# A change to a kernel

A Trainium2 kernel in raw Bass. Each change is traced through the code before it is run; then its result is given, and at the end why.

## The inputs

From the reference program:

~~~python
D_MODEL = 1024
BATCH = 1
SEQ = 1024
DEPTH = 1
DEC_BATCH = 1
DEC_SEQ = 32
PAST_LEN = 512
CHUNK = 64
EPS = 1e-6
GLA_HEADS = 4
GLA_DK = D_MODEL // 8
GLA_DV = D_MODEL // 4
GLA_LOWRANK = 16
GLA_TAU = 16.0
GLA_BLOCK = 16
DIFF_HEADS = 8
DIFF_HD = D_MODEL // (2 * DIFF_HEADS)
DIFF_VD = 2 * DIFF_HD
ROPE_THETA = 10000.0
Q_BLOCK = 128
PEER_HEADS = 8
PEER_NKEYS = 128
PEER_NEXPERTS = PEER_NKEYS * PEER_NKEYS
PEER_DKEY = 256
PEER_TOPK = 16
PEER_BLOCK = 256
GLA_QK_W = GLA_HEADS * GLA_DK
GLA_V_W = GLA_HEADS * GLA_DV
DIFF_QK_W = DIFF_HEADS * 2 * DIFF_HD
DIFF_V_W = DIFF_HEADS * DIFF_VD
IN_SIZES = (GLA_QK_W, GLA_QK_W, GLA_V_W, GLA_V_W, GLA_LOWRANK, DIFF_QK_W, DIFF_QK_W, DIFF_V_W, 2 * D_MODEL)
IN_WIDTH = 2 * GLA_QK_W + 2 * GLA_V_W + GLA_LOWRANK + 2 * DIFF_QK_W + DIFF_V_W + 2 * D_MODEL
kernel_name = 'hybrid_gla_diffattn_peer_stream_step'
F32 = jnp.float32
~~~

The reference program's inputs, by name, type and shape:

~~~text
x_prompt: float32 [1, 1024, 1024]
x_sample: float32 [1, 32, 1024]
c_prompt: float32 [1, 1024]
c_sample: float32 [1, 1024]
cache_k: float32 [1, 1, 512, 8, 128]
cache_v: float32 [1, 1, 512, 8, 128]
state_gla: float32 [1, 1, 4, 128, 256]
norm1_gain: float32 [1, 1024]
norm2_gain: float32 [1, 1024]
w_mod: float32 [1, 1024, 6144]
b_mod: float32 [1, 6144]
w_in: float32 [1, 1024, 8208]
w_alpha: float32 [1, 16, 512]
b_alpha: float32 [1, 512]
gla_gain: float32 [1, 256]
w_gla_out: float32 [1, 1024, 1024]
q_gain: float32 [1, 2, 64]
k_gain: float32 [1, 2, 64]
lam_q1: float32 [1, 64]
lam_k1: float32 [1, 64]
lam_q2: float32 [1, 64]
lam_k2: float32 [1, 64]
diff_gain: float32 [1, 128]
w_diff_out: float32 [1, 1024, 1024]
w_out: float32 [1, 1024, 1024]
w_pq: float32 [1, 1024, 2048]
sub_keys1: float32 [1, 128, 128]
sub_keys2: float32 [1, 128, 128]
peer_u: float32 [1, 16384, 1024]
peer_v: float32 [1, 16384, 1024]
~~~

## The kernel

This version passes the check below. Parts that the changes do not touch are left out, as marked.

~~~python
import concourse.bass as bass
from concourse import mybir
from contextlib import ExitStack
F32 = mybir.dt.float32
U32 = mybir.dt.uint32
ACT = mybir.ActivationFunctionType
ALU = mybir.AluOpType
AX = mybir.AxisListType
D = 1024
P = 128
KC = D // P
SEQ, DEC = 1024, 32
# ... lines 13 to 21 left out
BANK = 512
CH = 256
# ... lines 24 to 32 left out
FIRST = [g[0] for g in GROUPS]
# ... lines 34 to 51 left out
CONSTS = (("ident", P), ("causal", P), ("gla_gain", GDV), ("qk_gain", 2 * P), ("cos", (NT + 1) * HD // 2), ("sin", (NT + 1) * HD // 2),
          ("diff_gain", VD), ("w_low", KC * GLR), ("b_alpha", GH), ("sub", 2 * NKEY), ("lam", 4 * HD), ("stack", T),
# ... lines 54 to 77 left out
def weight_order(g):
# ... lines 79 to 90 left out
    for m in range(4):
        names += [("ga", m), ("go", m), ("gb", m), ("do", m)]
# ... lines 93 to 207 left out
def attend_costs(g):
    units, plan = ATTEND[g][:2]
    out = []
    for p in plan:
        c = 1.0
        if p["score"] is not None:
            keys = key_count(GROUPS[g][units[p["score"]][1]])
            c += 0.8 + 0.0035 * keys if keys <= BANK else 0.005 * keys
# ... lines 216 to 276 left out
        before = [("weigh", b - 1)] if b else []
# ... lines 278 to 286 left out
def trunk(nc, d):
# ... lines 288 to 291 left out
    def take(key, among):
        b = among[turn[0] % len(among)]
        turn[0] += 1
        sessions[key] = (b, counts[b])
        counts[b] += 1
        return sessions[key]
    used = []
    with ExitStack() as ctx:
# ... lines 300 to 309 left out
        at, consts = 0, {}
        for name, size in CONSTS:
            consts[name] = cst[:, at:at + size]
            at += size
        ident, causal, gla_gain = consts["ident"], consts["causal"], consts["gla_gain"]
        gains = consts["qk_gain"].rearrange("p (a c) -> p a c", a=2)
        cos, sin = (consts[n].rearrange("p (t c) -> p t c", c=HD // 2) for n in ("cos", "sin"))
        diff_gain, wl = consts["diff_gain"], consts["w_low"].rearrange("p (k c) -> p k c", k=KC)
        ba, subT = consts["b_alpha"], consts["sub"].rearrange("p (i n) -> p i n", i=2)
        lamv = consts["lam"].rearrange("p (a c) -> p a c", a=4)
        stack, half, iota = consts["stack"], consts["half"].rearrange("p (c t) -> p c t", c=2), consts["iota"]
# ... lines 321 to 326 left out
        W = [sb(f"w{i}", [P, KC * CH]) for i in range(NW)]
# ... lines 328 to 338 left out
        vst = area(2048, VBUF * CH, VBUF)
        rsq, rxa, rxb = area(7936, CH), area(9216, CH), area(9472, CH)
        ry, tab = area(9728, 6 * CH, 3, 2), area(11264, 2 * 2 * P, 2, 2)
# ... lines 342 to 348 left out
        prob, mixT = area(6144, 4 * SEQ, 2, 2), area(10240, 2 * BANK, 2)
# ... lines 350 to 379 left out
        partial = sb("rt_partial", [P, BANK])
# ... lines 381 to 383 left out
        mbias = ring[RING - 1][:, 0:6 * CH].rearrange("p (m c) -> p m c", c=CH)
        mrow = ring[RING - 1][:, 6 * CH:8 * CH].rearrange("p (m c) -> p m c", c=CH)
        mgain = ring[RING - 2][:, 0:2 * CH].rearrange("p (m c) -> p m c", c=CH)
        k_first = ring[RING - 3][:, 0:D].rearrange("p (h t) -> p h t", h=DH)
        v_first = ring[RING - 3][:, D:2 * D].rearrange("p (h c) -> p h c", h=DH)
        pair = [ctx.enter_context(nc.psum_tensor(f"pair{m}", [P, 2 * BANK], F32)) for m in range(2)]
        single = [ctx.enter_context(nc.psum_tensor(f"bank{b}", [P, BANK], F32)) for b in (4, 5)]
        bank = [pair[b // 2][:, b % 2 * BANK:(b % 2 + 1) * BANK] for b in range(4)] + [s[:] for s in single]
        acc = [ctx.enter_context(nc.psum_tensor(f"rt_acc{u}", [P, BANK], F32)) for u in range(2)]
        ALL = list(range(6))
        const_in, filled, act_step, dve_step = sem("const_in"), sem("filled"), sem("act_step"), sem("dve_step")
        w_in = [sem(f"w_in{i}") for i in range(NW)]
        bank_made = [sem(f"bank_made{b}") for b in range(6)]
        bank_free = [sem(f"bank_free{b}") for b in range(6)]
        bias_in, c_in, c_ready, md_part, md_row = sems("md", "bias_in c_in c_ready part row")
        late_made, late_free, kv_first = sem("md_late_made"), sem("md_late_free"), sem("at_first_in")
        md_out = [sem(f"md_out{i}") for i in range(2)]
        lam_ready, lam_exp, lam_done = sems("lam", "ready exp done")
        x_in = [sem(f"n_x_in{i}") for i in range(2)]
        n_squared, n_rstd, n_scaled = sems("n", "squared rstd scaled")
        rp_squared, rp_summed, rp_rstd, rp_summit, rp_scaled = sems("rp", "squared summed rstd rotated scaled")
        kr_out = [sem(f"rp_kr_out{i}") for i in range(3)]
        kt_out = [sem(f"rp_kt_out{i}") for i in range(KBUF)]
        v_out = [sem(f"dv_out{i}") for i in range(VBUF)]
        la_logged, la_ready = sems("la", "logged ready")
        gl_blocked, gl_decays, gl_keyed, gl_squared, gl_rstd, gl_tanh, gl_gated = sems(
            "gl", "blocked decays keyed squared rstd tanh gated")
        st_in, st_out = sems("st", "in out")
        at_scored, at_maxed, at_exped = ([sem(f"at_{n}{m}") for m in range(2)] for n in ("scored", "maxed", "exped"))
        at_mixed, at_turned, at_copied, at_applied, at_rescaled, at_summed, at_rooted, at_gained = sems(
            "at", "mixed turned copied applied rescaled summed rooted gained")
        mg_tanh, mg_done = sems("mg", "tanh done")
        x1_in, gate_in, scale_in, shift_in = sems("mx", "x1_in gate_in scale_in shift_in")
        mx_squared, mx_rstd, mx_shifted, x1_out = sems("mx", "squared rstd shifted x1_out")
        h2_out = [sem(f"mx_h2_out{i}") for i in range(2)]
        gate2_in, idx_ready, shifted, exped, prob_ready = sems("rt", "gate2_in idx_ready shifted exped prob_ready")
        dotted, gelued, weighted, added, copied, folded, gated2, y_ready = sems(
            "rt", "dotted gelued weighted added copied folded gated2 y_ready")
        rt_step = sem("rt_step")
        idx_in, prob_in, tokens_in, rows_in, y_out = ([sem(f"rt_{n}{u}") for u in range(2)]
                                                      for n in ("idx_in", "prob_in", "tokens_in", "rows_in", "y_out"))
        spread = sem("rt_spread")
        slot_in = [sem(f"rt_slot_in{s}", True) for s in range(RING)]
        block = ctx.enter_context(nc.Block())
        def places(g):
            return [(ti, t, ti * P, width(t)) for ti, t in enumerate(GROUPS[g])]
        def gla_units(g, last):
            return [(ti, t, ti * P, width(t), j) for ti, t in enumerate(GROUPS[g]) if (t == NT) == bool(last) for j in range(2)]
        def gla_base(g, p, last):
            n = len(GROUPS[g])
            return 4 * FIRST[g] + p * 2 * n + (len(gla_units(g, 0)) if last else 0)
        def y_place(kind, g, i):
            return g * 8 + (0 if kind == "dk" else 4) + i
        def rows_stored(j):
            return sum(len(GROUPS[i // 8]) for i in range(j % 3, j + 1, 3) if i % 8 < 4)
        def values_stored(g, i):
            return (4 * (FIRST[g] + len(GROUPS[g])) + VBUF - 1 - i) // VBUF
        def scale_of(g):
            return scale2 if NT in GROUPS[g] else gate1[:, 1, :]
        def sig_of(u):
            return sig[:, u // 4 % 2, u % 2, :]
        kv_done = []
        for g in range(NG):
            last = {}
            for k, row in enumerate(ATTEND[g][1]):
                if row["score"] is not None:
                    last[kv_load_of(g, row["score"])] = k
                if row["apply"] is not None:
                    m = kv_load_of(g, row["apply"][0]) + kv_lag(g)
                    last[m] = max(k, last.get(m, k))
            kv_done.append({k: [m for m in sorted(last) if last[m] == k] for k in set(last.values())})
        session_of, last_turn, out_session = {}, {}, {}
        for g in range(NG):
            for row in ATTEND[g][1]:
                out_session.update({(g, h): s for h, s in row["out"]})
                if row["turn"] is not None:
                    x, first, last, G, s = row["turn"]
                    session_of[G] = s
                    last_turn[g, x] = (G, s)
        @block.tensor
        def _(pe):
            pe.wait_ge(const_in, 32)
            pe.wait_ge(filled, FILLS)
            def weights(name):
# ... lines 468 to 473 stand in the diff
                if late:
                    dst, n = acc[part_ % 2], part_ - 2
                    if u == 0 and part_ > 3:
                        pe.wait_ge(late_free, part_ - 3)
                elif u == 0:
                    b, n = take(("mod", part_), ALL)
                    pe.wait_ge(bank_free[b], n)
                    pe.wait_ge(c_ready, 1)
                if not late:
                    b, n = sessions["mod", part_]
                    dst = bank[b]
                for kk in range(2):
                    for q in range(4):
                        mm = nc.tensor.matmul(dst[q * 32:(q + 1) * 32, 0:CH], c_pad[:, 2 * u + kk, :],
                                              wt[:, (kk * 4 + q) * CH:(kk * 4 + q + 1) * CH],
                                              start=(u == 0 and kk == 0), stop=(u == 3 and kk == 1))
                if u == 3 and late:
                    mm.then_inc(late_made, 1)
                    released[0, "mod", part_, u] = (late_made, n + 1)
                elif u == 3:
                    mm.then_inc(bank_made[b], 1)
                    released[0, "mod", part_, u] = (bank_made[b], n + 1)
                else:
                    mm.then_inc(md_part, 1)
                    released[0, "mod", part_, u] = (md_part, part_ * 3 + u + 1)
            def modcol(part_):
                b, n = take(("modcol", part_), ALL)
                pe.wait_ge(bank_free[b], n)
                pe.wait_ge(md_row, part_ + 1)
                for j in range(2):
                    tr = nc.tensor.transpose(bank[b][:, j * P:(j + 1) * P], mrow[:, part_, j * P:(j + 1) * P], ident)
                tr.then_inc(bank_made[b], 1)
            def norm(g, k):
                if not 0 <= k - 1 < len(GROUPS[g]):
                    return
                ti, t, c0, n = places(g)[k - 1]
                pe.wait_ge(n_scaled, t + 1)
                for i in range(2):
                    b, before = take(("n", t, i), ALL)
                    pe.wait_ge(bank_free[b], before)
                    for kk in range(4):
                        c = (4 * i + kk) * P
                        tr = nc.tensor.transpose(bank[b][:, kk * P:kk * P + n], nx[0:n, t % 2, c:c + P], ident[0:n, 0:n])
                    tr.then_inc(bank_made[b], 1)
            def tokens(key, wt, ti, src, among):
                c0, n = ti * P, width(GROUPS[key[1]][ti])
                b, before = take(key, among)
                pe.wait_ge(bank_free[b], before)
                for k in range(KC):
                    mm = nc.tensor.matmul(bank[b][0:n, 0:CH], src[:, k, c0:c0 + n], wt[:, k * CH:(k + 1) * CH],
                                          start=(k == 0), stop=(k == KC - 1))
                mm.then_inc(bank_made[b], 1)
                return bank_made[b], before + 1
            def channels(key, wt, j, src):
                n = columns(key[1])
                b, before = take(key, ALL)
                pe.wait_ge(bank_free[b], before)
                for k in range(KC):
                    mm = nc.tensor.matmul(bank[b][:, 0:n], wt[:, k * CH + j * P:k * CH + (j + 1) * P], src[:, k, 0:n],
                                          start=(k == 0), stop=(k == KC - 1))
                mm.then_inc(bank_made[b], 1)
                return bank_made[b], before + 1
            def rotary(kind, g, n):
                nt = len(GROUPS[g])
                among = ALL
                if kind == "dk" and n == 0:
                    for t in GROUPS[g]:
                        for i in range(2):
                            b, before = sessions["n", t, i]
                            pe.wait_ge(bank_free[b], before + 1)
                if n < 4 * nt:
                    i, ti = n // nt, n % nt
                    at_end = tokens((kind, g, i, ti), weights((g, kind, i)), ti, hT, among)
                    released[g, kind, i] = at_end
                if n >= 4 and (n - 4) % nt == nt - 1 and (n - 4) // nt < 4:
                    i = (n - 4) // nt
                    j3 = y_place(kind, g, i)
                    pe.wait_ge(rp_scaled, j3 + 1)
                    for j in range(2):
                        b, before = take((kind + "T", g, i, j), among)
                        pe.wait_ge(bank_free[b], before)
                        for ti, t, c0, m in places(g):
                            tr = nc.tensor.transpose(bank[b][:, c0:c0 + m], ry[0:m, j3 % 3, ti, j * P:(j + 1) * P], ident[0:m, 0:m])
                        tr.then_inc(bank_made[b], 1)
            def dv(g, n):
                nt = len(GROUPS[g])
                if n < 4 * nt:
                    i, ti = n // nt, n % nt
                    released[g, "dv", i] = tokens(("dv", g, i, ti), weights((g, "dv", i)), ti, hT, ALL)
            def gla_qk(kind, g, p, j):
                released[g, kind, p] = channels((kind, g, p, j), weights((g, kind, p)), j, hT)
            def la(g, p, j):
                n = columns(g)
                if j == 0:
                    if p == 1:
                        return
                    b, before = take(("low", g), ALL)
                    pe.wait_ge(bank_free[b], before)
                    for k in range(KC):
                        mm = nc.tensor.matmul(bank[b][0:GLR, 0:n], wl[:, k, :], hT[:, k, 0:n], start=(k == 0), stop=(k == KC - 1))
                    mm.then_inc(bank_made[b], 1)
                    return
                b, before = sessions["low", g]
                pe.wait_ge(bank_free[b], before + 1)
                h = 2 * p + j - 1
                b, before = take(("la", g, p, j - 1), ALL)
                pe.wait_ge(bank_free[b], before)
                nc.tensor.matmul(bank[b][:, 0:n], wa[:, h * GDK:(h + 1) * GDK], lowT[0:GLR, 0:n],
                                 start=True, stop=True).then_inc(bank_made[b], 1)
            def gla_v(g, p, i):
                nt = len(GROUPS[g])
                if i < 2 * nt:
                    j, ti = i // nt, i % nt
                    released[g, "gv", 2 * p + j] = tokens(("gv", g, p, j, ti), weights((g, "gv", 2 * p + j)), ti, hT, ALL)
            def gla(g, p, last, k):
                units, base = gla_units(g, last), gla_base(g, p, last)
                if 0 <= k - 2 < len(units):
# ... lines 591 to 596 stand in the diff
                    pe.wait_ge(bank_free[b], before + 1)
                    if x >= 2:
                        b, before = sessions["kv", g, p, units[x - 2][1], units[x - 2][4]]
                        pe.wait_ge(bank_free[b], before + 1)
                    if x < 2 and t == NT:
                        pe.wait_ge(st_in, 16 * (p + 1))
                    v = gv[0:n, ti, j * GDV:(j + 1) * GDV]
                    bo, before = take(("go", g, p, t, j), [(2, 5, 4)[(base + x) % 3]])
                    pe.wait_ge(bank_free[bo], before)
                    nc.tensor.matmul(bank[bo][0:n, 0:GDV], attn[0:n, x % 2, 0:n], v, start=True, stop=False)
                    nc.tensor.matmul(bank[bo][0:n, 0:GDV], q_cum[:, x % 2, 0:n], s, start=False, stop=True).then_inc(bank_made[bo], 1)
                    b, before = sessions["kt", g, p, t, j]
                    pe.wait_ge(bank_free[b], before + 1)
                    b, before = take(("kv", g, p, t, j), [3])
                    pe.wait_ge(bank_free[b], before)
                    nc.tensor.matmul(bank[b][:, 0:GDV], k_tok[0:n, x % 2, :], v, start=True, stop=True).then_inc(bank_made[b], 1)
                if 0 <= k - 1 < len(units):
                    x = k - 1
# ... lines 615 to 620 stand in the diff
                                              e_blk[:, x % 2, i * GBLK:(i + 1) * GBLK], start=True, stop=True)
                    mm.then_inc(bank_made[b], 1)
                    b, before = take(("kt", g, p, t, j), [1])
                    pe.wait_ge(bank_free[b], before)
                    nc.tensor.transpose(bank[b][0:n, 0:P], e_end[:, x % 2, 0:n], ident).then_inc(bank_made[b], 1)
            def gla_gate(g, p, i):
                nt = len(GROUPS[g])
                if i < 2 * nt:
                    j, ti = i // nt, i % nt
                    released[g, "gr", 2 * p + j] = tokens(("gr", g, p, j, ti), weights((g, "gr", 2 * p + j)), ti, hT, ALL)
                if nt <= i - 2 < 2 * nt:
                    ti, t, c0, n = places(g)[i - 2 - nt]
                    pe.wait_ge(gl_gated, 4 * FIRST[g] + p * 2 * nt + i - 1)
                    b, before = take(("oT", g, p, ti), ALL)
                    pe.wait_ge(bank_free[b], before)
                    for c in range(4):
                        tr = nc.tensor.transpose(bank[b][:, c * P:c * P + n], gv[0:n, ti, c * P:(c + 1) * P], ident[0:n, 0:n])
                    tr.then_inc(bank_made[b], 1)
            def attend(g, k):
                units, plan = ATTEND[g][:2]
                row, base = plan[k], 8 * FIRST[g]
                nt = len(GROUPS[g])
                if k == 0:
                    for b in range(6):
                        pe.wait_ge(bank_free[b], counts[b])
                for h, s in row["out"]:
                    pe.wait_ge(at_gained, g * DH + h + 1)
                    pe.wait_ge(at_copied, s)
                    for ti, t, c0, n in places(g):
                        tr = nc.tensor.transpose(bank[4][:, c0:c0 + n], aout[0:n, (h * nt) % (6 // nt * nt) + ti, :], ident[0:n, 0:n])
                    tr.then_inc(at_turned, 1)
                if row["turn"] is not None:
                    x, first, last, G, s = row["turn"]
                    t = GROUPS[g][units[x][1]]
                    n = width(t)
                    pe.wait_ge(at_mixed, base + x + 1)
                    pe.wait_ge(at_copied, s)
                    for kt, w in key_tiles(t)[first:first + 4]:
                        tr = nc.tensor.transpose(bank[4][0:w, (kt - first) * P:(kt - first) * P + n],
# ... lines 660 to 665 stand in the diff
                    n, nk = width(t), key_count(t)
                    if g == 0:
                        pe.wait_ge(kv_first, 32)
                        keys_of = k_first[:, h, :]
                    else:
                        slot = (g, "kv", kv_load_of(g, x))
                        keys_of = weights(slot)
                    wide = nk > BANK or (x > 0 and key_count(GROUPS[g][units[x - 1][1]]) > BANK)
                    o = BANK * (x % 2) if nk <= BANK else 0
                    if x == 0:
                        b, before = sessions["dqT", g, 3, 1]
                        pe.wait_ge(bank_free[b], before + 1)
                    for m in range(2):
                        rows = slice(m * HD, (m + 1) * HD)
                        pe.wait_ge(at_exped[m], base + max(0, x if wide else x - 1))
                        for c in range(0, nk, BANK):
                            w = min(BANK, nk - c)
                            mm = nc.tensor.matmul(pair[m][0:n, o + c:o + c + w], qd[rows, h, c0:c0 + n], keys_of[rows, c:c + w],
                                                  start=True, stop=True)
                            if c + w == nk:
                                mm.then_inc(at_scored[m], 1)
# ... lines 687 to 692 stand in the diff
                    n, tiles = width(t), key_tiles(t)
                    if g == 0:
                        v = v_first[:, h:h + 1, :]
                    else:
                        slot = (g, "kv", kv_load_of(g, x) + kv_lag(g))
                        v = weights(slot)[:, D:].rearrange("p (t c) -> p t c", c=VD)
                    pe.wait_ge(at_copied, session_of[G] + 1)
                    if first == 0:
                        pe.wait_ge(at_rescaled, base + x)
                    for kt, w in tiles[first:first + 4]:
                        mm = nc.tensor.matmul(bank[5][0:n, 0:VD], mixT[0:w, G % 2, (kt - first) * P:(kt - first) * P + n], v[0:w, kt, :],
                                              start=(kt == 0), stop=(kt == len(tiles) - 1))
                    mm.then_inc(at_applied, 1)
                    if g > 0:
                        released[slot] = (at_applied, G + 1)
            def merge(g, i):
                if i == 32:
                    return
                m, src, j = i // 8, i // 2 % 4, i % 2
                if i == 0:
                    pe.wait_ge(at_copied, ATTEND[g][3])
                    pe.wait_ge(at_rescaled, 8 * FIRST[g] + len(ATTEND[g][0]))
                    for p in range(2):
                        for ti in range(len(GROUPS[g])):
                            b, before = sessions["oT", g, p, ti]
                            pe.wait_ge(bank_free[b], before + 1)
                name = ("ga", "go", "gb", "do")[src]
                released[g, name, m] = channels(("mg", g, i), weights((g, name, m)), j, (hT, oaT, hT, qd)[src])
            def mix(g, i):
                nt = len(GROUPS[g])
                if i == 0:
                    pe.wait_ge(mg_done, 8 * (g + 1))
                if i < 4 * nt:
                    c, ti = i // nt, i % nt
                    released[g, "wo", c] = tokens(("mo", g, c, ti), weights((g, "wo", c)), ti, mT, ALL)
            def shift(g, k):
                if not 0 <= k - 2 < len(GROUPS[g]):
                    return
                ti, t, c0, n = places(g)[k - 2]
                pe.wait_ge(mx_shifted, t + 1)
                for i in range(2):
                    b, before = take(("h2T", t, i), ALL)
                    pe.wait_ge(bank_free[b], before)
                    for kk in range(4):
                        c = (4 * i + kk) * P
                        tr = nc.tensor.transpose(bank[b][:, kk * P:kk * P + n], h2b[t % 2][0:n, c:c + P], ident[0:n, 0:n])
                    tr.then_inc(bank_made[b], 1)
            def keys(g, h, i):
                if h == 0 and i == 0:
                    for t in GROUPS[g]:
                        for j in range(2):
                            b, before = sessions["h2T", t, j]
                            pe.wait_ge(bank_free[b], before + 1)
                if h < PH:
                    released[g, "pq", h] = channels(("kq", g, h, i), weights((g, "pq", h)), i, h2T)
                if 0 < h <= PH and i == 1:
                    for j in range(2):
                        b, before = sessions["kq", g, h - 1, j]
                        pe.wait_ge(bank_free[b], before + 1)
                    b, before = take(("ks", g, h - 1), ALL)
                    pe.wait_ge(bank_free[b], before)
                    for ti, t, c0, n in places(g):
                        for j in range(2):
                            c = ti * CH + j * P
                            mm = nc.tensor.matmul(bank[b][0:n, c:c + P], qc[:, (h - 1) % 2, j, c0:c0 + n], subT[:, j, :],
                                                  start=True, stop=True)
                    mm.then_inc(bank_made[b], 1)
            def weigh(b):
                u, q = b // NB, b % NB
                if q == 0 and u >= 2:
                    pe.wait_ge(gated2, u - 1)
                pe.wait_ge(weighted, b + 1)
                for i in range(B):
                    slot = ring[(b * B + i) % RING]
                    for c in range(2):
                        a = 2 * i + c
                        mm = nc.tensor.matmul(acc[u % 2][a * T:(a + 1) * T, :], diag[b % 2][:, i, :],
                                              slot[:, D + c * BANK:D + (c + 1) * BANK], start=(q == 0), stop=(q == NB - 1))
                mm.then_inc(added, 1)
                if q == 2 and u > 0:
                    fold(u - 1)
            def fold(u):
                pe.wait_ge(copied, u + 1)
                for a in range(COPIES):
                    mm = nc.tensor.matmul(acc[u % 2][a * T:(a + 1) * T, 0:QC], half[:, a // 2, :],
                                          partial[:, (a % 2) * QC:(a % 2 + 1) * QC], start=True, stop=True)
                mm.then_inc(folded, 1)
            stages = {"mod": mod, "modcol": modcol, "norm": norm, "dv": dv, "la": la, "gv": gla_v, "gla": gla, "gr": gla_gate,
                      "at": attend, "merge": merge, "mix": mix, "shift": shift, "keys": keys, "weigh": weigh}
            for kind, *args in order("tensor"):
                if kind in ("dk", "dq"):
                    rotary(kind, *args)
# ... lines 785 to 789 left out
        def finished(item):
# ... lines 791 to 803 left out
            if kind == "merge":
                return [(a[0], ("ga", "go", "gb", "do")[a[1] // 2 % 4], a[1] // 8)] if a[1] < 32 and a[1] % 2 == 1 else []
# ... lines 806 to 812 left out
        def _(act):
# ... lines 814 to 851 left out
            def rotary(kind, g, tick):
                nt, first = len(GROUPS[g]), 8 * FIRST[g] + (0 if kind == "dk" else 4 * len(GROUPS[g]))
                u = tick - 1
                if 0 <= u < 4 * nt:
# ... lines 856 to 859 left out
                    nc.scalar.activation(rsq[0:n, :], bank[b][0:n, 0:CH], ACT.Square, scale=HD ** -0.5).then_inc(rp_squared, 1)
# ... lines 861 to 880 left out
            def dv(g, tick):
                nt, u = len(GROUPS[g]), tick - 1
                if 0 <= u < 4 * nt:
# ... lines 884 to 888 left out
                    nc.scalar.activation(vst[0:n, v % VBUF, :], bank[b][0:n, 0:CH], ACT.Copy).then_inc(bank_free[b], 1)
# ... lines 890 to 938 left out
            def gla(g, p, last, k):
                units, base = gla_units(g, last), gla_base(g, p, last)
# ... lines 941 to 946 left out
                if k < len(units):
# ... lines 948 to 954 left out
                    act.wait_ge(gl_blocked, base + k + 1)
# ... lines 956 to 969 left out
                if 0 <= k - 3 < len(units):
# ... lines 971 to 973 left out
                    b, before = sessions["go", g, p, t, j]
                    act.wait_ge(bank_made[b], before + 1)
                    act.wait_ge(gl_squared, base + x)
                    nc.scalar.activation(gsq[0:n, :], bank[b][0:n, 0:GDV], ACT.Square, scale=GDV ** -0.5,
                                         accum_out=gms[0:n, c:c + 1]).then_inc(gl_squared, 1)
                    if c == 1:
                        act.wait_ge(gl_squared, base + x + 1)
# ... lines 981 to 997 left out
            def attend(g, k):
                units, plan = ATTEND[g][:2]
                row, base, nt = plan[k], 8 * FIRST[g], len(GROUPS[g])
                for h, s in row["out"]:
                    act.wait_ge(at_turned, s + 1)
                    nc.scalar.activation(qd[:, h, 0:columns(g)], bank[4][:, 0:columns(g)], ACT.Copy).then_inc(at_copied, 1)
                for h in row["root"]:
                    c = h % (6 // nt) * nt
                    act.wait_ge(at_summed, base + (h + 1) * nt)
                    settle(nc.scalar.activation(aln[:, c:c + nt], ams[:, c:c + nt], ACT.Ln, bias=eps[:], scale=1.0 / VD))
                    nc.scalar.activation(arstd[:, c:c + nt], aln[:, c:c + nt], ACT.Exp, scale=-0.5).then_inc(at_rooted, 1)
                for x in row["exp"]:
                    t = GROUPS[g][units[x][1]]
                    n, nk = width(t), key_count(t)
                    o = BANK * (x % 2) if nk <= BANK else 0
                    if x >= 2:
                        act.wait_ge(at_turned, last_turn[g, x - 2][1] + 1)
                    for m in range(2):
                        act.wait_ge(at_maxed[m], base + x + 1)
# ... lines 1017 to 1019 left out
                if row["turn"] is not None:
                    x, first, last, G, s = row["turn"]
# ... lines 1022 to 1025 left out
                    act.wait_ge(at_applied, max(0, G - 1))
                    nc.scalar.activation(mixT[0:w, G % 2, 0:m * P].rearrange("p (j t) -> p j t", j=m)[:, :, 0:n],
                                         bank[4][0:w, 0:m * P].rearrange("p (j t) -> p j t", j=m)[:, :, 0:n],
                                         ACT.Copy).then_inc(at_copied, 1)
# ... lines 1030 to 1100 left out
        def _(dve):
# ... lines 1102 to 1117 left out
            def modrow(part_):
# ... lines 1119 to 1126 left out
                if part_ > 1:
                    dve.wait_ge(late_made, part_ - 1)
                    nc.vector.tensor_tensor(mrow[:, i, :], acc[i][:, 0:CH], mbias[:, part_, :], ALU.add).then_inc(late_free, 1)
                    dve.wait_ge(late_free, part_ - 1)
                else:
                    b, before = sessions["mod", part_]
                    dve.wait_ge(bank_made[b], before + 1)
                    nc.vector.tensor_tensor(mrow[:, i, :], bank[b][:, 0:CH], mbias[:, part_, :], ALU.add).then_inc(bank_free[b], 1)
# ... lines 1135 to 1167 left out
            def rotary(kind, g, tick):
# ... lines 1169 to 1182 left out
                if 0 <= u < 4 * nt:
# ... lines 1184 to 1193 left out
                    nc.vector.tensor_tensor(rxa[0:n, :].rearrange("p (h c) -> p h c", h=2),
                                            bank[b][0:n, 0:CH].rearrange("p (h c) -> p h c", h=2), own, ALU.mult)
                    src = bank[b][0:n, 0:CH].rearrange("p (h m e c) -> p h m e c", h=2, m=2, e=2)
# ... lines 1197 to 1235 left out
            def gla(g, p, last, k):
                units, base = gla_units(g, last), gla_base(g, p, last)
# ... lines 1238 to 1246 left out
                if k < len(units):
                    ti, t, c0, n, j = units[k]
                    c = k % 2
                    if k >= 2:
                        dve.wait_ge(gl_decays, base + k - 1)
# ... lines 1252 to 1257 left out
                for x in range(k - 5, k - 3) if k % 2 == 1 and 0 <= k - 5 < len(units) else ():
                    ti, t, c0, n, j = units[x]
                    b, before = sessions["go", g, p, t, j]
                    dve.wait_ge(gl_rstd, base + x + 1)
# ... lines 1262 to 1276 left out
                if 0 <= k - 1 < len(units):
# ... lines 1278 to 1281 left out
                    dve.wait_ge(gl_decays, base + x + 1)
                    if x >= 2:
                        b, before = sessions["go", g, p, units[x - 2][1], units[x - 2][4]]
# ... lines 1285 to 1291 left out
            def gla_gate(g, p, i):
                nt, u = len(GROUPS[g]), i - 1
                if 0 <= u < 2 * nt:
                    ti, t, c0, n = places(g)[u % nt]
                    j = u // nt
                    b, before = sessions["go", g, p, t, j]
# ... lines 1298 to 1305 left out
            def attend(g, k):
                units, plan = ATTEND[g][:2]
                row, base, nt = plan[k], 8 * FIRST[g], len(GROUPS[g])
                slots = 6 // nt
                for x in row["rescale"]:
                    h, ti = units[x]
                    n, c = width(GROUPS[g][ti]), h % slots * nt + ti
                    if h >= slots:
                        dve.wait_ge(at_copied, out_session[g, h - slots] + 1)
# ... lines 1315 to 1317 left out
                    dve.wait_ge(at_rescaled, base + x + 1)
                    dve.wait_ge(at_summed, base + x)
# ... lines 1320 to 1328 left out
                for x in row["combine"]:
                    t = GROUPS[g][units[x][1]]
                    n, nk, c = width(t), key_count(t), x % 2
                    dve.wait_ge(at_exped[0], base + x + 1)
                    dve.wait_ge(at_exped[1], base + x + 1)
# ... lines 1334 to 1338 left out
                if row["score"] is not None:
# ... lines 1340 to 1342 left out
                    o = BANK * (x % 2) if nk <= BANK else 0
                    for m in range(2):
                        dve.wait_ge(at_scored[m], base + x + 1)
# ... lines 1346 to 1369 left out
            def mix(g, i):
# ... lines 1371 to 1373 left out
                c, cols = u // nt, slice(u // nt * CH, (u // nt + 1) * CH)
# ... lines 1375 to 1380 left out
                settle(nc.vector.tensor_tensor(bank[b][0:n, 0:CH], bank[b][0:n, 0:CH], gate1[0:n, stream(t), cols], ALU.mult))
                nc.vector.tensor_tensor(x1[0:n, ti, cols], bank[b][0:n, 0:CH], x1[0:n, ti, cols], ALU.add).then_inc(bank_free[b], 1)
# ... lines 1383 to 1399 left out
            def keys(g, h, i):
# ... lines 1401 to 1405 left out
                for ti, t, c0, n in places(g):
                    cp = nc.vector.tensor_copy(sc[t % 2][0:n, 2 * hh:2 * hh + 2, :],
                                               bank[b][0:n, ti * CH:(ti + 1) * CH].rearrange("p (j n) -> p j n", j=2))
# ... lines 1409 to 1541 left out
        def _(sp):
# ... lines 1543 to 1582 left out
            sp.dma_start(cst[:], d["consts"]).then_inc(const_in, 16)
# ... lines 1584 to 1587 left out
            for q in range(4):
                sp.dma_start(mbias[q * 32:q * 32 + 2, :, :], d["b_mod"][0].rearrange("(m q c) -> q m c", q=4, c=CH)[q:q + 1]
                             .to_broadcast([2, 6, CH])).then_inc(bias_in, 16)
                for i, name in enumerate(("norm1_gain", "norm2_gain")):
                    sp.dma_start(mgain[q * 32:q * 32 + 2, i, :], d[name][0:1, q * CH:(q + 1) * CH].to_broadcast([2, CH])).then_inc(bias_in, 16)
            def modrow(part_):
# ... lines 1594 to 1596 left out
                for q in range(4):
                    c = (part_ - 2) * D + q * CH
                    sp.dma_start(d["mod"][:, c:c + CH], mrow[q * 32:q * 32 + 2, part_ % 2, :]).then_inc(md_out[part_ % 2], 16)
# ... lines 1600 to 1659 left out
            def merge(g, i):
                if i == 2:
                    sp.wait_ge(at_copied, ATTEND[g][3])
# ... lines 1663 to 1758 left out
def _unit(i, name):
    import numpy as np
    kind, n = name[0], name[1]
    if kind == "mod":
        rows = i["w_mod"][0].reshape(P, KC, 6, 4, CH)
        return np.ascontiguousarray(rows[:, 2 * name[2]:2 * name[2] + 2, n]).reshape(P, KC * CH)
    first = {"gq": 0, "gk": GH * GDK, "gv": 2 * GH * GDK, "gr": 2 * GH * GDK + GH * GDV, "dq": W_D, "dk": W_D + D, "dv": W_D + 2 * D,
             "ga": W_GATE, "gb": W_GATE + D, "go": 0, "do": 0, "wo": 0, "pq": 0}[kind] + n * CH
    full = i[{"go": "w_gla_out", "do": "w_diff_out", "wo": "w_out", "pq": "w_pq"}.get(kind, "w_in")][0]
    return np.ascontiguousarray(full[:, first:first + CH].reshape(KC, P, CH).transpose(1, 0, 2)).reshape(P, KC * CH)
def _inputs(inputs):
# ... lines 1770 to 1788 left out
    parts = {"ident": np.eye(P), "causal": np.triu(np.ones((P, P))), "gla_gain": rows(i["gla_gain"]),
             "qk_gain": rows(np.stack([i["q_gain"].reshape(-1), i["k_gain"].reshape(-1)])), "cos": tiles(np.cos(ang)), "sin": tiles(np.sin(ang)),
             "diff_gain": rows(i["diff_gain"]), "w_low": low, "b_alpha": i["b_alpha"][0].reshape(GH, P).T,
             "sub": np.concatenate([i["sub_keys1"][0].T, i["sub_keys2"][0].T], axis=1),
             "lam": rows(np.stack([i[n][0] for n in ("lam_q1", "lam_k1", "lam_q2", "lam_k2")])),
             "stack": np.tile(np.eye(DEC), (P // DEC, 1)), "half": half.reshape(P, -1), "iota": rows(np.arange(TOPK))}
    out["consts"] = np.ascontiguousarray(np.concatenate([parts[n].astype(np.float32) for n, _ in CONSTS], axis=1))
# ... lines 1796 to 1812 left out
~~~

## The check

Each version is built for the chip and then run in the instruction-level simulator with its race detector on. The run must end, and the outputs must be finite and agree with the reference within bounds. A version can fail by a data race, a semaphore race, a deadlock, NaN or inf, wrong values, a read of memory that it has not written, or a refusal by the build. The simulator fills memory that was never written with NaN and refuses most reads of bytes that still belong to an earlier tile.

## Change 1, to the kernel above

~~~diff
--- before.py
+++ after.py
@@ -468,6 +468,8 @@
                 j = WPOS[name]
                 pe.wait_ge(w_in[j % NW], 16 * load_count(j))
                 return W[j % NW]
+            def keep_awake(b):
+                nc.tensor.matmul(bank[b][:, BANK - CH:BANK], ident, consts["sub"], start=True, stop=True)
             def mod(part_, u):
                 wt = weights((0, "mod", part_, u))
                 late = part_ > 1
@@ -591,6 +593,7 @@
                     x = k - 2
                     ti, t, c0, n, j = units[x]
                     s = state[:, 2 * p + j, :]
+                    keep_awake(1)
                     b, before = sessions["attn", g, p, t, j]
                     pe.wait_ge(bank_free[b], before + 1)
                     b, before = sessions["gv", g, p, j, ti]
@@ -615,6 +618,8 @@
                     ti, t, c0, n, j = units[x]
                     b, before = take(("attn", g, p, t, j), [0])
                     pe.wait_ge(bank_free[b], before)
+                    if k >= 2:
+                        keep_awake(1)
                     pe.wait_ge(gl_keyed, base + x + 1)
                     for i in range(n // GBLK):
                         mm = nc.tensor.matmul(bank[b][0:n, i * GBLK:(i + 1) * GBLK], k_blk[:, i, 0:n],
@@ -660,6 +665,7 @@
                                                  prob[0:n, x % 2, 0, kt * P:kt * P + w], ident[0:n, 0:n])
                     tr.then_inc(at_turned, 1)
                 if row["score"] is not None:
+                    keep_awake(5)
                     x = row["score"]
                     h, ti = units[x]
                     t, c0 = GROUPS[g][ti], ti * P
@@ -687,6 +693,7 @@
                     if g > 0:
                         released[slot] = (at_scored[1], base + x + 1)
                 if row["apply"] is not None:
+                    keep_awake(5)
                     x, first, last, G = row["apply"]
                     h, ti = units[x]
                     t = GROUPS[g][ti]
~~~

### Trace

1. The diff, hunk by hunk.
- Hunk 1: new `keep_awake(b)`, a matmul into `bank[b][:, 256:512]` from `ident` and `consts["sub"]`, `start=True, stop=True`, with no wait and no increment.
- Hunk 2: `keep_awake(1)` heads the `k - 2` block of `gla`; bank 1 holds the `"kt"` sessions.
- Hunk 3: `keep_awake(1)` for `k >= 2` in the `k - 1` block, after `bank_free[0]`.
- Hunk 4: `keep_awake(5)` heads the score block of `attend`; bank 5 holds the apply sums.
- Hunk 5: `keep_awake(5)` heads the apply block.

2. Operands. `ident` is [128, 128]. `("sub", 2 * NKEY)` gives [128, 256] with 128 keys, matching `CH = 256`. The output is 128 partitions by 256 fp32 columns, inside one bank. Both inputs arrive with `cst`, and `pe.wait_ge(const_in, 32)` opens the TensorE stream, so they are written first. No space grows and no semaphore count changes, so no new deadlock arises.

3. What a call does to its bank. The Trainium skill, PSUM — Partial Sum Buffer, states that a first matmul clears the written-bits of the whole 2 KiB bank on the quadrants it writes, and leaves the data. It also states that two engines on one bank and quadrant collide even on disjoint columns. Writing columns 256:512 therefore protects against neither: each call is a write to all four quadrants of the bank.

4. Hunk 2, bank 1. The `k - 1` block ends with `take(("kt", g, p, t, j), [1])`, `pe.wait_ge(bank_free[b], before)` and `nc.tensor.transpose(bank[b][0:n, 0:P], e_end[:, x % 2, 0:n], ident).then_inc(bank_made[b], 1)`.
- k = 1: unit 0 is transposed into bank 1, session n0; `bank_made[1]` reaches n0 + 1.
- k = 2: x = 0, and `keep_awake(1)` is the first instruction of the block.
- The wait for the reader of session n0 is `b, before = sessions["kt", g, p, t, j]`, `pe.wait_ge(bank_free[b], before + 1)`. It stands further down, after the two `go` matmuls.

Is the evacuation of bank 1 ordered before the new write? The reader's lines are left out. The later matmul reads `k_tok[0:n, x % 2, :]` from SBUF after that wait, and TensorE cannot read PSUM, so another engine reads bank 1 between `bank_made[1]` = n0 + 1 and `bank_free[1]` = n0 + 1. Within `gla`, no wait lies between the transpose and the new matmul. The call falls inside the reader's window, with no edge either way. A middle trip (k = 3, x = 1, session n0 + 1) and the last (k = len(units) + 1) repeat this. Stages that `order("tensor")` may place between ticks are left out; none printed waits on a `"kt"` session. This is an unordered TensorE write to a bank under read.

5. Hunk 3. For k = 2 the `k - 2` block has already run and waited `bank_free[1] >= n0 + 1`. The next `kt` transpose comes after the call, on the same engine, and overwrites with no accumulation. For k = 1 the guard skips the call. This site is closed by that `"kt"` wait.

6. Hunks 4 and 5, readers of bank 5. The apply writes `bank[5][0:n, 0:VD]`, and its guard is `if first == 0: pe.wait_ge(at_rescaled, base + x)`. That wait holds the new sum until unit x − 1 has been rescaled by VectorE. In hunk 5 the call precedes this wait. For x = 1, first = 0, the write lands while the rescale of unit 0 may still use bank 5; the rescale read itself is left out. Hunk 4 has the same gap: the waits before it are `at_gained`, `at_copied` and `at_mixed`, whose link to the latest rescale depends on the unprinted plan. At k = 0 the six `bank_free` waits cover the call.

7. Accumulation in bank 5. Tiles are applied four at a time, `tiles[first:first + 4]`, with `start=(kt == 0)`. A unit with 8 key tiles (1024 keys) takes first = 0, then first = 4. Hunk 5 runs before the second part and clears the bits of columns 0:128. The matmul for kt = 4 has `start=False` and overwrites, so tiles 0 to 3 are lost. Every unit with more than four key tiles gets a wrong sum on every schedule. The values stay finite.

8. Weighing. The lost sum of step 7 is certain. The missing order of step 4 is structural, arises on the first `gla` unit during the run, and recurs on every unit; step 6 adds a second site. The forecast is a PSUM bank conflict reported by the race detector, with the lost sum of step 7 as the next fault if the detector judged by bytes alone.

Verdict before the run: it fails with a data race (chance of passing: 4 in 100).

### Result

The version failed with a data race.

~~~text
PsumBankConflict: PSUM bank conflict (core 0): Activation READ(pair0) and the earlier PE WRITE(pair0) both use PSUM bank 1, partitions 0-31, and nothing orders them: the earlier instruction is PE instruction #216 and engine Activation is only synchronized with PE instructions through #215.
Prior Instruction I-338 :  PE Matmult out=[dt.float32@pair0_set+768:[[1024, 128], [1, 256]]] in=[dt.float32@cst_set+1604:[[2228, 128], [1, 256]], dt.float32@cst_set:[[2228, 128], [1, 128]]] start_tensor_calc=True stop_tensor_calc=True tile_size=(128, 128) tile_position=(0, 0) 
Current Instruction I-11999 : ACT Activation wait:S[bank_made1]>=6 out=[dt.float32@dense_set+6912:[[12936, 128], [1, 128]]] in=[dt.float32@pair0_set+512:[[1024, 128], [1, 128]], 0, 1, 0] func=ActivationFunctionType.Copy  update:S[bank_free1]++1
~~~

## Trying a fix

Step 4 found it: PE #216 is hunk 2's `keep_awake(1)` at k = 2, #215 the transpose counted by `bank_made1>=6`, I-11999 the evacuation. The repair puts the call behind the `"kt"` wait. Hunks 4 and 5 (steps 6, 7) need a freed bank and no open sum.

~~~diff
--- before.py
+++ after.py
@@ -594,5 +594,4 @@
                     ti, t, c0, n, j = units[x]
                     s = state[:, 2 * p + j, :]
-                    keep_awake(1)
                     b, before = sessions["attn", g, p, t, j]
                     pe.wait_ge(bank_free[b], before + 1)
@@ -611,4 +610,5 @@
                     b, before = sessions["kt", g, p, t, j]
                     pe.wait_ge(bank_free[b], before + 1)
+                    keep_awake(1)
                     b, before = take(("kv", g, p, t, j), [3])
                     pe.wait_ge(bank_free[b], before)
@@ -666,5 +666,4 @@
                     tr.then_inc(at_turned, 1)
                 if row["score"] is not None:
-                    keep_awake(5)
                     x = row["score"]
                     h, ti = units[x]
@@ -685,4 +684,6 @@
                         rows = slice(m * HD, (m + 1) * HD)
                         pe.wait_ge(at_exped[m], base + max(0, x if wide else x - 1))
+                        if m == 0:
+                            keep_awake(o // BANK)
                         for c in range(0, nk, BANK):
                             w = min(BANK, nk - c)
@@ -694,5 +695,4 @@
                         released[slot] = (at_scored[1], base + x + 1)
                 if row["apply"] is not None:
-                    keep_awake(5)
                     x, first, last, G = row["apply"]
                     h, ti = units[x]
@@ -707,4 +707,5 @@
                     if first == 0:
                         pe.wait_ge(at_rescaled, base + x)
+                        keep_awake(5)
                     for kt, w in tiles[first:first + 4]:
                         mm = nc.tensor.matmul(bank[5][0:n, 0:VD], mixT[0:w, G % 2, (kt - first) * P:(kt - first) * P + n], v[0:w, kt, :],
~~~

Each moved call now follows the wait that already guards a real write to its bank: `"kt"` for bank 1, `at_exped[0]` for the score bank, `at_rescaled` for bank 5. The score matmul starts afresh, and bank 5 is touched only before a sum's first tile. No wait or count is added, so no deadlock is expected. The remaining risk is a stage in the unprinted order that holds bank 1 between `gla` ticks. Chance of passing: 88 in 100.

The patched version passed the check.

The run confirms that the four placements pass together; no hunk was tested alone, and the patched version was not run on a chip. The patch cures the fault, with no added wait. It gives up the filler before parts with `first > 0`, moves the score filler off bank 5, and lets the fillers of hunks 2, 4 and 5 start only after later waits; hunk 3's call stays where it was. That `at_exped` and `at_rescaled` cover the reads of the score banks and of bank 5 rests partly on left-out lines. That #215 is the transpose, and that k is 2, are inferences: the message names neither.

## Why change 1 failed

The deciding rule is in the Trainium skill, PSUM — Partial Sum Buffer: two engines need an order per bank and quadrant, even on disjoint columns. In the original kernel the next transpose into bank 1 followed `pe.wait_ge(bank_free[b], before)`, which protected the reader.

A chip would be harmed whenever the two accesses overlap: the same page reports `PSUM_COLLISION`, status 1004 and wrong data for the reader (not run).

The trace in hindsight. Step 4 decided it, with the bank rule of step 3. Step 4 inferred the reader from left-out lines; the message shows a ScalarE Copy of 128 columns that increments `bank_free1`. Its doubt about stages between ticks is settled for this pair, since the write is #216 and ScalarE is synchronized through #215. Step 4's remark that no printed stage waits on a `"kt"` session is too wide: a stage that draws bank 1 from `ALL` waits on `bank_free[1]` up to the same count, and `attend` at k = 0 waits on all six banks. No such wait ordered this pair. Step 8's doubt is settled too: between two engines in PSUM the detector judges by bank and partitions, not only by bytes. Step 8's "first `gla` unit" is likely, but the message does not name the unit. Steps 6 and 7 describe faults that no run showed; the patched version moved both bank 5 calls, so its pass does not test them. The forecast's doubt about a stage holding bank 1 between ticks did not come true in the run.

To carry over. When a filler matmul is added to keep TensorE busy, treat it as a write to the whole PSUM bank on the quadrants it covers: check that it is ordered against every access of another engine to that bank and those quadrants, as by the wait that frees the bank from its last reader, and that its `start=True` does not fall inside an accumulation open there. Unused columns give no protection against either.
